# A change to a kernel

A Trainium2 kernel in raw Bass. Each change is traced through the code before it is run; then its result is given, and at the end why.

## The inputs

From the reference program:

~~~python
D_MODEL = 2048
BATCH = 1
SEQ = 256
DEPTH = 1
CHUNK = 64
EPS = 1e-6
N_MOD = 9
D_FF = 5632
SSD_D_INNER = 2048
SSD_HEAD_DIM = 64
SSD_HEADS = SSD_D_INNER // SSD_HEAD_DIM
SSD_GROUPS = 8
SSD_STATE = 128
SSD_CONV = 4
SSD_XBC = SSD_D_INNER + 2 * SSD_GROUPS * SSD_STATE
ATT_HEADS = 16
ATT_KV_HEADS = 4
ATT_HEAD_DIM = 128
ATT_WIDTH = ATT_HEADS * ATT_HEAD_DIM
ATT_KV_WIDTH = ATT_KV_HEADS * ATT_HEAD_DIM
IDX_HEADS = 16
IDX_HEAD_DIM = 64
TOPK_MAX = 256
Q_BLOCK = 128
ALIBI_MAX_BIAS = 8.0
N_BRANCH = 2
IN_SPLITS = (SSD_D_INNER, SSD_XBC, SSD_HEADS, ATT_WIDTH, ATT_KV_WIDTH, ATT_KV_WIDTH,
             IDX_HEADS * IDX_HEAD_DIM, IDX_HEAD_DIM, IDX_HEADS, N_BRANCH * D_MODEL)
D_IN_PROJ = sum(IN_SPLITS)
kernel_name = 'hybrid_ssd_dsa_macaron_block'
~~~

The reference program's inputs, by name, type and shape:

~~~text
x: float32 [1, 256, 2048]
c: float32 [1, 2048]
positions: int32 [1, 256]
w_ada: float32 [1, 2048, 18432]
b_ada: float32 [1, 18432]
norm_ffn1: float32 [1, 2048]
ffn1_w1: float32 [1, 2048, 5632]
ffn1_w3: float32 [1, 2048, 5632]
ffn1_w2: float32 [1, 5632, 2048]
norm_mix: float32 [1, 2048]
w_in: float32 [1, 2048, 14448]
ssd_conv_w: float32 [1, 4, 4096]
ssd_conv_b: float32 [1, 4096]
ssd_dt_bias: float32 [1, 32]
ssd_a_log: float32 [1, 32]
ssd_d: float32 [1, 32]
ssd_norm: float32 [1, 2048]
q_norm: float32 [1, 128]
k_norm: float32 [1, 128]
w_br_ssd: float32 [1, 2048, 2048]
w_br_att: float32 [1, 2048, 2048]
w_out: float32 [1, 2048, 2048]
norm_ffn2: float32 [1, 2048]
ffn2_w1: float32 [1, 2048, 5632]
ffn2_w3: float32 [1, 2048, 5632]
ffn2_w2: float32 [1, 5632, 2048]
~~~

## The kernel

This version passes the check below. Parts that the changes do not touch are left out, as marked.

~~~python
from contextlib import ExitStack
import numpy as np
import concourse.bass as bass
from concourse import mybir
F32 = mybir.dt.float32
F32R = mybir.dt.float32r
I32 = mybir.dt.int32
ALU = mybir.AluOpType
ACT = mybir.ActivationFunctionType
AX = mybir.AxisListType
P = 128
T = 256
HALF = T // P
D = 2048
KT = D // P
FF = 5632
NB = 512
FBLK = FF // NB
QB = D // NB
UNIT = 2 * NB
UPB = KT // 2
RAW = 4
SPLIT = 4
LAG = 3
WIDE = T + 32
SHIFT = slice(T, T + 2)
EPS = 1e-6
CHUNK = 64
N_MOD = 9
ADA_COLS = 1024
ADA_RING = 4
ADA_DEEP = 8
ADA_AHEAD = 6
FEWER_FROM = 18
N_ADA = N_MOD * D // ADA_COLS
# ... lines 36 to 42 stand in the diff
LOOP_FROM = (4, 2)
BLOCKED_FROM = (4, 1)
BLOCKED = tuple(FBLK - 1 - o for o in BLOCKED_FROM)
# ... lines 46 to 52 stand in the diff
GROUPS = 8
Z0 = 0
XS0 = 2048
B0 = 4096
C0 = 5120
DT0 = 6144
Q0 = 6176
K0 = 8224
V0 = 8736
QI0 = 9248
KI0 = 10272
WI0 = 10336
G0 = 10352
HEADS = 16
KVH = 4
HD = 128
IDX_H = 16
TOPK = min(256, T // 4)
NEG = -1.0e30
TAKEN = -3.0e38
MASKED = 1.0e30
class At:
    def __init__(self, n0, per=0, trip=0):
        self.n0, self.per, self.trip = n0, per, trip
    def __add__(self, k):
        return At(self.n0 + k, self.per, self.trip)
    def slot(self, ring):
        assert self.per % ring == 0
        return self.n0 % ring
    def count(self, each=1, plus=0):
        n = self.n0 // each + plus
        if self.per == 0:
            return n
        assert self.per % each == 0
        return self.trip * (self.per // each) + n
def build(nc, x, c, positions, w_ada, b_ada, norm_ffn1, ffn1_w1, ffn1_w3, ffn1_w2, norm_mix, w_in,
          ssd_conv_w, ssd_conv_b, ssd_dt_bias, ssd_a_log, ssd_d, ssd_norm, q_norm, k_norm,
          w_br_ssd, w_br_att, w_out, norm_ffn2, ffn2_w1, ffn2_w3, ffn2_w2, out):
    ctx = ExitStack()
    base = [0]
    origin = (nc.sbuf_base + 63) // 64 * 64
    def place(name, offset, shape, dt=F32):
        return nc.alloc_sbuf_tensor_at(name, [P, *shape], dt, offset=origin + offset)
    def region(size):
        at = base[0]
        base[0] += (size + 31) // 32 * 32
        return at
    KB = 1024
    raw = place("raw", region(RAW * UNIT * 4), [RAW, UNIT])
    w_hi = place("w_hi", region(SPLIT * UNIT * 4), [SPLIT, UNIT], F32R)
    w_lo = place("w_lo", region(SPLIT * UNIT * 4), [SPLIT, UNIT], F32R)
    xT = place("xT", region(2 * KT * T * 4), [2, KT, T], F32R)
    xT_hi, xT_lo = xT[:, 0], xT[:, 1]
    xT_raw = place("xT_raw", base[0] - KT * T * 4, [KT, T])
    at_h = region(16 * KB)
    h = place("h", at_h, [HALF, D])
    at_y = region(16 * KB)
    y = place("y", at_y, [HALF, D])
    vecT = place("vecT", region(114 * 4), [114])
    convT = place("convT", region(128 * 4), [128])
    badaT = place("badaT", region(144 * 4), [144])
    modT = place("modT", region(144 * 4), [144])
    cact = place("cact", region(KT * 4), [KT])
    ident = place("ident", region(P * 4), [P])
    upper = place("upper", region(P * 4), [P])
    ones = place("ones", region(P * 4), [P])
    scale_col = place("scale_col", region(KT * 4), [KT])
    ssum = place("ssum", region(8 * 4), [HALF, QB])
    row_sums = place("row_sums", region(8), [HALF])
    rstd = place("rstd", region(8), [HALF])
    rbase = place("rbase", region(8), [HALF])
    mhalf = place("mhalf", region(8 * 4), [8])
    key_pos = place("key_pos", region(T * 4), [T])
    key_chunk = place("key_chunk", region(T * 4), [T])
    query_pos = place("query_pos", region(8), [HALF])
    query_chunk = place("query_chunk", region(8), [HALF])
    dt_bias = place("dt_bias", region(SSD_H * 4), [SSD_H])
    a_exp = place("a_exp", region(SSD_H * 4), [SSD_H])
    skip = place("skip", region(SSD_H * 4), [SSD_H])
    xs_blk = place("xs_blk", at_h, [BANDS, UNIT // BANDS])
    xs_raw = place("xs_raw", at_h + 4 * KB, [BANDS, UNIT // BANDS])
    kiT = place("kiT", region(T * 4), [T])
# ... lines 135 to 141 stand in the diff
    sp_p = place("sp_p", region(HALF * SSD_H * 4), [HALF, SSD_H])
    acum = place("acum", region(4 * SSD_H * 4), [4, SSD_H])
    q_scale = place("q_scale", region(4), [1])
    y_sum = place("y_sum", region(8), [HALF])
    y_base = place("y_base", region(8), [HALF])
    y_rstd = place("y_rstd", region(8), [HALF])
    h_sum = place("h_sum", region(32), [8])
    h_base = place("h_base", region(32), [8])
    h_rstd = place("h_rstd", region(32), [8])
    top8 = place("top8", region(HALF * 32), [HALF, 8])
    row_max = place("row_max", region(16), [2, HALF])
    row_sum = place("row_sum", region(16), [2, HALF])
    row_inv = place("row_inv", region(16), [2, HALF])
    fold_w = place("fold_w", region((P + 3 * FOLD) * 4), [P + 3 * FOLD])
    fold_tmp = place("fold_tmp", region(FOLD_COLS * 4), [FOLD_COLS])
    at_temp = (base[0] + 2 * P - 1) // (2 * P) * (2 * P)
    ada_raw = place("ada_raw", at_temp, [ADA_RING, ADA_COLS])
    ada_more = place("ada_more", at_temp + 52 * KB, [ADA_DEEP - ADA_RING, ADA_COLS])
    ada_acc = [place("ada_acc0", at_temp + 16 * KB, [ADA_COLS]), place("ada_acc1", at_temp + 40 * KB, [ADA_COLS])]
    silu_a = place("silu_a", at_temp + 20 * KB, [HALF, NB])
    act_tok = place("act_tok", at_temp + 24 * KB, [HALF, NB])
    silu_fm = silu_a[:].rearrange("p s (k t) -> p (s k) t", t=T)
    act_fm = act_tok[:].rearrange("p s (k t) -> p (s k) t", t=T)
    aT_hi = place("aT_hi", at_temp + 28 * KB, [4, T], F32R)
    aT_lo = place("aT_lo", at_temp + 32 * KB, [4, T], F32R)
    act_blk = place("act_blk", at_temp + 64 * KB, [BANDS, UNIT // BANDS])
    aT_raw = place("aT_raw", at_temp + 68 * KB, [BANDS, UNIT // BANDS])
    aT2_hi = place("aT2_hi", at_temp + 56 * KB, [4, T], F32R)
    aT2_lo = place("aT2_lo", at_temp + 60 * KB, [4, T], F32R)
    norm_tmp = place("norm_tmp", at_temp + 20 * KB, [2, 2, T])
    vecs = place("vecs", at_temp + 36 * KB, [P])
    c_row = place("c_row", at_temp + 39 * KB + 64, [P])
    convs = place("convs", at_temp + 36 * KB + 512, [P])
    badas = place("badas", at_temp + 37 * KB, [2, P])
    pos_row = place("pos_row", at_temp + 38 * KB, [T], I32)
    pos_col = place("pos_col", at_temp + 39 * KB, [HALF], I32)
    xs = place("xs", at_temp + 20 * KB, [GROUPS, HALF, T])
    front_fm = place("front_fm", at_temp + 21 * KB, [T])
    ki_tok = place("ki_tok", at_temp + 20 * KB, [HALF, 2, 64])
    zs = place("zs", at_temp + 36 * KB, [GROUPS, HALF, T])
    cum_rows = place("cum_rows", at_temp + 22 * KB, [T])
    cum_spread = place("cum_spread", at_temp + 76 * KB, [2, 4, T])
    yT_hi = place("yT_hi", at_temp + 20 * KB, [KT, T], F32R)
    yT_lo = place("yT_lo", at_temp + 36 * KB, [KT, T], F32R)
    bT = place("bT", at_temp + 52 * KB, [GROUPS, T])
    cT = place("cT", at_temp + 60 * KB, [GROUPS, T])
    qiT = place("qiT", at_temp + 68 * KB, [IDX_H // 2, T])
    oT_hi = place("oT_hi", at_temp + 52 * KB, [KT, T], F32R)
    oT_lo = place("oT_lo", at_temp + 68 * KB, [KT, T], F32R)
    PADW = T + 4
    padded = place("padded", at_y, [2, 4, PADW])
    conv = place("conv", at_y + 9 * KB, [4, T])
    decay = place("decay", at_y, [3, 4, P])
    x_far = place("x_far", at_y + 2 * KB, [4, 64])
    y_far = place("y_far", at_y + 3 * KB, [4, 64])
    cb = place("cb", at_y + 6 * KB, [3, P])
    xdt = place("xdt", at_y + 8 * KB, [HALF, 4, 64])
    yg = place("yg", at_y + 10 * KB, [HALF, T])
    yg2 = place("yg2", at_y + 12 * KB, [HALF, T])
    y_raw_t = place("y_raw_t", at_y + 14 * KB, [BANDS, P])
    qT_hi = place("qT_hi", at_y, [4, T], F32R)
    qT_lo = place("qT_lo", at_h + 4 * KB, [4, T], F32R)
    probs = place("probs", at_y + 4 * KB, [2, HALF, T])
    pT_hi = place("pT_hi", at_y + 8 * KB, [2, 2, T], F32R)
    pT_lo = place("pT_lo", at_y + 12 * KB, [2, 2, T], F32R)
    sg0 = place("sg0", at_h, [HALF, NB])
    sg1 = place("sg1", at_h + 4 * KB, [HALF, NB])
    kT_hi = place("kT_hi", at_h + 8 * KB, [KVH, T], F32R)
    vt_hi = place("vt_hi", at_h + 12 * KB, [HALF, NB], F32R)
    mrg_blk = place("mrg_blk", at_h + 8 * KB, [BANDS, UNIT // BANDS])
    mT_raw = place("mT_raw", at_h + 12 * KB, [BANDS, UNIT // BANDS])
    qn = place("qn", at_temp, [HALF, NB])
    sq = place("sq", at_temp + 4 * KB, [HALF, NB])
    dist = place("dist", at_temp + 8 * KB, [HALF, T])
    score = place("score", at_temp + 10 * KB, [HALF, T])
    banned = place("banned", at_temp + 12 * KB, [HALF, T])
    rel = place("rel", at_temp + 14 * KB, [2, HALF, T])
    kT_lo = place("kT_lo", at_temp + 10 * KB, [KVH, T], F32R)
    vt_lo = place("vt_lo", at_temp + 14 * KB, [HALF, NB], F32R)
    mT_hi = place("mT_hi", at_temp, [4, T], F32R)
# ... lines 222 to 249 left out
    ada_used = sem("ada_used")
# ... lines 251 to 423 left out
    LATE = (43, 16)
# ... lines 425 to 489 left out
    BLOCK = 3 * UPB
    SECOND = 2 * UPB
    PEELED = (len(EARLY), FIRST + SECOND + BLOCK)
    BODY = 2 * BLOCK
    CLOSING = [(9, 0), (9, 1), (10, 0), (10, 1), (9, 2), (10, 2), (9, 3), (10, 3)]
    CLOSING_BANK = (6, 4, 6, 4)
    PIECES_OUT = ((0, 0, NB, 4), (1, 0, NB // 2, 5), (1, NB // 2, NB // 2, 0))
    MIX_CLOSING = [(o - FBLK + QB, q) for o, q in CLOSING]
    mod_cols = lambda chunk: slice(chunk * KT, (chunk + 1) * KT)
    def rows_cols(w, row, cols):
        return w[row:row + 2 * P, cols].rearrange("(k p) n -> p k n", p=P)
    def blocked(o):
        f, i = divmod(o.n0, FBLK)
        return BLOCKED_FROM[f] <= i < FBLK - 1
    def moves_before(o):
        return o - BLOCKED_FROM[0] if o < FBLK else BLOCKED[0] + o - FBLK - BLOCKED_FROM[1]
    def moves(o):
        return o + (moves_before(o.n0) - o.n0)
    def turns(o):
        before = sum(1 for i in range(o.n0) if not blocked(At(i)) and i != FBLK)
        return At(before) if blocked(o) else o + (before - o.n0)
    def span(start, size):
        return slice(start, start + size) if isinstance(start, int) else bass.ds(start, size)
    def ffn_sources(f, first, i):
        w1, w3, w2 = ffn_w[f]
        if first:
            cols = (slice(0, NB), slice(0, NB), slice(NB, 2 * NB))
            return [rows_cols((w1, w3, w1)[w], 2 * P * j, cols[w]) for w in range(3) for j in range(UPB)]
        w2_rows = w2[span(i * NB, NB), :]
        cols = span((i + 1) * NB, NB)
        if isinstance(i, int) and i == 0:
            return [rows_cols(w3, 2 * P * u, cols) for u in range(UPB)] + ffn_w2_sources(w2_rows)
        return ([rows_cols(w1, 2 * P * u, cols) for u in range(UPB)] + ffn_w2_sources(w2_rows)
                + [rows_cols(w3, 2 * P * u, cols) for u in range(UPB)])
    def ffn_w2_sources(w2_rows):
        return [rows_cols(w2_rows, 2 * P * k, slice(q * NB, (q + 1) * NB)) for q in range(QB) for k in range(2)]
    def closing_sources(f):
        w1, w3, w2 = ffn_w[f]
        cols = slice((FBLK - 1) * NB, FBLK * NB)
        quarter = {o: ffn_w2_sources(w2[o * NB:(o + 1) * NB, :]) for o in (FBLK - 2, FBLK - 1)}
        return ([rows_cols(w, 2 * P * u, cols) for w in (w1, w3) for u in range(UPB)]
                + [quarter[o][2 * q + k] for o, q in CLOSING for k in range(2)])
    def mix_source(n):
        b = max(i for i in range(NW) if start[i] <= n)
        return rows_cols(w_in[0], 2 * P * (n - start[b]), slice(WBLOCKS[b][2], WBLOCKS[b][2] + NB))
    def block_sources(w, cols):
        return [rows_cols(w, 2 * P * u, cols) for u in range(UPB)]
    def merge_sources(b, trip):
        sl = (lambda base: slice(base, base + NB)) if b == 0 else (lambda base: bass.ds(trip * NB + (base + NB), NB))
        parts = block_sources(w_in[0], sl(G0)) + block_sources(w_in[0], sl(G0 + D))
        if b:
            parts += ffn_w2_sources(w_out[0][bass.ds(trip * NB, NB), :])
        return parts + block_sources(w_br_ssd[0], sl(0)) + block_sources(w_br_att[0], sl(0))
    def ada_source(e, k):
        return w_ada[0][k * P:(k + 1) * P, span(e * ADA_COLS, ADA_COLS)]
    def ada_slot(m):
        first, merge, ffn2 = ADA_FIRST * KT, ADA_MERGE * KT, ADA_FFN2 * KT
        if m.n0 < first:
            return m.n0 % ADA_DEEP, landed_first(m.n0), None
        if m.n0 < merge:
            return m.n0 % ADA_RING, (m + -first).count(each=ADA_RING, plus=1), m.count(plus=1 - ADA_RING)
        landed = (merge - first) // ADA_RING
        if m.n0 < ffn2:
            return 2 + m.n0 % 2, (m + -merge).count(each=2, plus=landed + 1), m.count(plus=-1)
        slot = m.n0 % ADA_RING
        before = landed + ((ffn2 - merge) // 2 if slot >= 2 else 0)
        return slot, (m + -ffn2).count(each=ADA_RING, plus=before + 1), max(m.n0 + 1 - ADA_RING, ffn2)
    def first_sources_of(m):
        e = set_of(m)
        tile, count = SET_TILES[e]
        each = 4 // count
        k = (m - SET_START[e]) * each
        rows = [w_ada[0][(k + r) * P:(k + r + 1) * P, 0:2 * D].rearrange("p (c n) -> p c n", c=2) for r in range(each)]
        return [row[:, :, tile * P:(tile + count) * P] for row in rows]
    def landed_first(m):
        return sum(4 // SET_TILES[set_of(i)][1] for i in range(m % ADA_DEEP, m + 1, ADA_DEEP))
    def ada_row(slot):
        return ada_raw[:, slot, :] if slot < ADA_RING else ada_more[:, slot - ADA_RING, :]
    def ada_shared(m):
        return sum(1 for i in ADA_SHARE if i < m)
# ... lines 570 to 576 stand in the diff
        elif where == "trip":
            at = [i * 5 // 4 for i in range(ADA_TRIP * KT)]
        elif where == "merge":
            at = [1 + 2 * i for i in range(KT)]
        else:
            at = [1 + i * 7 // 4 for i in range(KT)]
        return at.index(w) if w in at else None
    def light(w):
# ... lines 585 to 591 stand in the diff
            return None
        return MIXED_AT.get(n - MIX if n < FRONT else n - FRONT_END + 2 * UPB)
    BATCHES = ((ADA_FIRST, ADA_MIX), (ADA_MIX, ADA_FFN2), (ADA_FFN2, N_ADA))
    def turn_bank(j):
        return 2 + j % 2
    def norm_base(f):
        return (0, MIX, ffn_base[1])[f]
    def twice(cols):
        return cols.rearrange("p (k o) -> p k o", o=1).broadcast_to((P, KT, 2))
    SECOND_BANKS = (2, 0, 2, 4)
    as2 = lambda t: t.rearrange("p (k n) -> p k n", k=2)
    def by_tokens(t, half):
        return t[:, :, half * P:(half + 1) * P].rearrange("p k (b t) -> p k b t", t=32)
    y_blk = yg[:].rearrange("p s (b n) -> p (s b) n", n=P)
    def y_bands(k):
        return y_raw_t[:].rearrange("p b (k s t) -> p k s b t", s=HALF, t=32)[:, k]
    def y_tokens(t, col):
        return t[:, col, :].rearrange("p (s b t) -> p s b t", s=HALF, t=32)
    def by_bands(half, src=aT_raw):
        return src[:].rearrange("p b (k s t) -> p s k b t", s=HALF, t=32)[:, half]
    block = ctx.enter_context(nc.Block())
    @block.sync
    def _(sp):
        def load_unit(n, source):
            s = n.slot(RAW)
            if n.n0 >= RAW:
                sp.wait_ge(split_ready, n.count(plus=1 - RAW))
            sp.dma_start(as2(raw[:, s, :]), source).then_inc(raw_in[s], 16)
        def load_ada(m, source):
            slot, _, free = ada_slot(m)
            if free is not None:
                sp.wait_ge(ada_used, free)
            sp.dma_start(ada_row(slot), source).then_inc(ada_in[slot], 16)
        sp.dma_start(h[:], x[0].rearrange("(s p) d -> p s d", p=P)).then_inc(x_in, 16)
        for u in range(LATE[0]):
            if u < RAW:
                sp.wait_ge(ada_used, ada_own(FIRST_UNITS_AFTER[u]))
            load_unit(At(u), early_source(u))
        for f in range(2):
            n = ffn_base[f]
            if f == 0:
                peeled = [early_source(u) for u in range(len(EARLY))]
            else:
                peeled = ffn_sources(f, True, 0) + ffn_sources(f, False, 0) + ffn_sources(f, False, 1)
            for u, source in enumerate(peeled):
                if f or u >= LATE[0]:
                    load_unit(At(n + u), source)
                i = ada_unit_after(f, u)
                if i is not None:
                    e, k = divmod(i, KT)
                    e += (ADA_FIRST, ADA_FFN2)[f]
                    if f and i == 0:
                        sp.wait_ge(unit_done, n)
                    load_ada(At(e * KT + k), ada_source(e, k))
            with sp.Fori(0, TRIPS[f]) as trip:
                pair_of_blocks = [source for e in range(2) for source in ffn_sources(f, False, trip * 2 + (LOOP_FROM[f] + e))]
                for u, source in enumerate(pair_of_blocks):
                    load_unit(At(n + PEELED[f] + u, BODY, trip), source)
                    k = ada_unit_after("trip", u)
                    if f == 0 and k is not None:
                        e = ADA_FIRST + ADA_PEELED[0]
                        load_ada(At(e * KT + k, ADA_TRIP * KT, trip), ada_source(trip * ADA_TRIP + (e + k // KT), k % KT))
            pair_of_blocks = ffn_sources(f, False, FBLK - 3) + closing_sources(f)
            for u, source in enumerate(pair_of_blocks):
                load_unit(At(n + PEELED[f] + TRIPS[f] * BODY + u), source)
                k = ada_unit_after("trip", u)
                if f == 0 and k is not None:
                    e = ADA_MIX - ADA_TRIP + k // KT
                    load_ada(At(e * KT + k % KT), ada_source(e, k % KT))
            if f == 1:
                break
            for n in range(MIX, M0):
                for g in range(GROUPS):
                    if n == ssd_start[g] - 2:
                        if g == 0:
                            sp.wait_ge(cum_stored, 16)
                        if g >= 2:
                            sp.wait_ge(seg_bent, g - 1)
                        sp.dma_start(cum_spread[:, g % 2], cum_dram[4 * g:4 * g + 4, :].rearrange("(o r) n -> o r n", o=1)
                                     .broadcast_to((P, 4, T))).then_inc(cum_in[g % 2], 16)
# ... lines 672 to 694 left out
            gate_cols = [slice(base + (QB - 1) * NB, base + QB * NB) for base in (G0, G0 + D)]
# ... lines 696 to 717 left out
    def _(pool):
# ... lines 719 to 723 left out
        nc.gpsimd.affine_select(out=ident[:], in_=ident[:], compare_op=ALU.not_equal, fill=1.0, base=0,
                                pattern=[[1, P]], channel_multiplier=-1).then_inc(consts, 1)
        nc.gpsimd.affine_select(out=upper[:], in_=upper[:], compare_op=ALU.is_ge, fill=0.0, base=0,
                                pattern=[[1, P]], channel_multiplier=-1).then_inc(consts, 1)
        nc.gpsimd.memset(fold_w[:], 0.0).then_inc(fold_w_ready, 1)
        for g in range(P // FOLD):
            pool.wait_ge(fold_w_ready, g + 1)
            nc.gpsimd.affine_select(out=fold_w[:, 3 * FOLD:4 * FOLD], in_=fold_w[:, 3 * FOLD:4 * FOLD],
                                    compare_op=ALU.not_equal, fill=1.0, base=FOLD * g,
                                    pattern=[[1, FOLD]], channel_multiplier=-1).then_inc(fold_w_ready, 1)
# ... lines 734 to 748 left out
        def load_first(m):
# ... lines 750 to 762 left out
            for r, source in enumerate(sources):
                size = ADA_COLS // len(sources)
# ... lines 765 to 830 left out
    def _(act):
# ... lines 832 to 978 left out
        def ffn(f):
# ... lines 980 to 989 left out
            def second(n, o):
# ... lines 991 to 1008 left out
            if f:
                second(At(n0 + FIRST), At(o0))
# ... lines 1011 to 1348 left out
    def _(dve):
# ... lines 1350 to 1370 left out
                nc.vector.scalar_tensor_tensor(out=acc[:], in0=src, scalar=cact[:, k:k + 1], in1=acc[:],
                                               op0=ALU.mult, op1=ALU.add).then_inc(ada_used, 1)
        def ada_acc_of(e):
            return ada_acc[e.n0 % 2 if ADA_FIRST <= e.n0 < ADA_MIX or e.n0 >= ADA_FFN2 else 0]
        def fold(e, which=range(ADA_COLS // FOLD_COLS)):
            parts = ADA_COLS // FOLD_COLS
            blocks = FOLD_COLS // FOLD
            i = max(i for i in range(3) if BATCHES[i][0] <= e.n0)
            at = e + -BATCHES[i][0]
            where = fold_s[:, at.n0, :] if e.per == 0 else fold_s[:, bass.ds(at.trip * at.per + at.n0, 1), :]
            dve.wait_ge(ada_used, At((e.n0 + 1) * KT, e.per * KT, e.trip).count())
            for c in which:
                steps = At(1 + 2 * ((e.n0 - ADA_FIRST) * parts + c), 2 * e.per * parts, e.trip)
                dve.wait_ge(fold_step, steps.count())
                nc.vector.transpose(fold_tmp[:], ada_acc_of(e)[:, c * FOLD_COLS:(c + 1) * FOLD_COLS]).then_inc(fold_step, 1)
                dve.wait_ge(fold_step, steps.count(plus=1))
                dst = where[:, c * blocks:(c + 1) * blocks] if e.per == 0 else where[:, 0, c * blocks:(c + 1) * blocks]
                nc.vector.tensor_reduce(dst, fold_tmp[:].rearrange("p (b r) -> p b r", r=FOLD), AX.X, ALU.add).then_inc(fold_step, 1)
        def mods_out(i, bank):
            e, last = BATCHES[i]
            cols = slice(8 * e, 8 * last)
            dve.wait_ge(fold_summed, i + 1)
            nc.vector.tensor_tensor(modT[:, cols], psum[:, bank, 0:8 * (last - e)], badaT[:, cols],
                                    ALU.add).then_inc(mod_ready, last - e)
        def mod_first(e):
            tile, count = SET_TILES[e]
            def both(t):
                return t[:, 0:2 * KT].rearrange("p (c k) -> p c k", c=2)[:, :, tile:tile + count]
            dve.wait_ge(ada_summed, e + 1)
            nc.vector.tensor_tensor(both(modT), psum[:, 4 + e % 2, 0:2 * count].rearrange("p (c k) -> p c k", c=2),
                                    both(badaT), ALU.add).then_inc(mod_ready, 1)
            dve.wait_ge(mod_ready, e + 1)
            part = slice(tile, tile + count)
            nc.vector.scalar_tensor_tensor(out=scale_col[:, part], in0=modT[:, mod_cols(1)][:, part], scalar=1.0,
                                           in1=vecT[:, KT:2 * KT][:, part], op0=ALU.add, op1=ALU.mult).then_inc(scale_ready, 1)
        nc.vector.memset(fold_tmp[:], 0.0).then_inc(fold_step, 1)
        dve.wait_ge(rows_turned, 1)
        nc.vector.tensor_copy(vecT[:, 0:KT], psum[:, 1, 0:KT]).then_inc(cols_ready, 1)
        def columns():
            dve.wait_ge(rows_turned, 2)
            nc.vector.tensor_copy(vecT[:, KT:114], psum[:, 0, KT:114])
            nc.vector.tensor_copy(convT[:], psum[:, 0, 128:256])
            nc.vector.tensor_copy(badaT[:], psum[:, 0, 256:400]).then_inc(cols_ready, 1)
        def position_rows():
            dve.wait_ge(pos_in, 16 * 5)
            dve.wait_ge(cols_ready, 2)
            nc.vector.tensor_scalar(q_scale[:], vecT[:, 112:113], float(HD ** -0.5), None, ALU.mult).then_inc(q_scale_ready, 1)
            nc.vector.tensor_copy(key_pos[:], pos_row[:])
            nc.vector.tensor_copy(query_pos[:], pos_col[:]).then_inc(pos_ready, 1)
            dve.wait_ge(pos_ready, 1)
            nc.vector.tensor_scalar(pos_row[:], pos_row[:], 6, None, ALU.arith_shift_right)
            nc.vector.tensor_scalar(pos_col[:], pos_col[:], 6, None, ALU.arith_shift_right).then_inc(pos_ready, 1)
            dve.wait_ge(pos_ready, 2)
            nc.vector.tensor_copy(key_chunk[:], pos_row[:])
            nc.vector.tensor_copy(query_chunk[:], pos_col[:]).then_inc(pos_ready, 1)
        def sum_squares(f):
            dve.wait_ge(squares, QB * (f + 1))
            nc.vector.tensor_reduce(row_sums[:], ssum[:], AX.X, ALU.add).then_inc(sums_ready, 1)
        dve.wait_ge(cact_ready, 1)
        def ada_first(m):
            e = set_of(m)
            each = 4 // SET_TILES[e][1]
            k = (m - SET_START[e]) * each
            acc, row = ada_acc[e % 2], ada_row(m % ADA_DEEP)
            dve.wait_ge(first_in[m % ADA_DEEP], landed_first(m) * 16)
            if k == 0:
                if e >= 2:
                    dve.wait_ge(ada_summed, e - 1)
            else:
                dve.wait_ge(ada_used, ada_own(m))
            size = ADA_COLS // each
            for r in range(each):
                cols = slice(r * size, (r + 1) * size)
                if k == 0:
                    ins = nc.vector.tensor_scalar(acc[:, cols], row[:, cols], cact[:, r:r + 1], None, ALU.mult)
                else:
                    ins = nc.vector.scalar_tensor_tensor(out=acc[:, cols], in0=row[:, cols], scalar=cact[:, k + r:k + r + 1],
                                                         in1=acc[:, cols], op0=ALU.mult, op1=ALU.add)
            ins.then_inc(ada_used, 1 + N_SHARE if m == PIECES - 1 else 1)
        peeled = [0, 0]
# ... lines 1451 to 1461 stand in the diff
        def ada_mixed():
            while mixed[0] < done[0]:
                if mixed_step(mixed[0]):
                    e, k, part = mixed_step(mixed[0])
                    if part is None:
                        ada_add(At(e * KT + k), k)
                    else:
                        fold(At(e), (part,))
                mixed[0] += 1
        def scale_out(f, mods):
            dve.wait_ge(mod_ready, mods)
            nc.vector.scalar_tensor_tensor(out=scale_col[:], in0=modT[:, mod_cols((1, 4, 7)[f])], scalar=1.0,
                                           in1=vecT[:, 16 * (f + 1):16 * (f + 1) + KT], op0=ALU.add,
                                           op1=ALU.mult).then_inc(scale_ready, 1)
        def lo(f, j):
            shift = mod_cols((0, 3, 6)[f]).start
            dve.wait_ge(xhi_ready, UPB * f + j + 1)
            if f == 0:
                ins = nc.vector.tensor_tensor(xT_lo[:, 2 * j:2 * j + 2, :], norm_tmp[:, j % 2], xT_hi[:, 2 * j:2 * j + 2, :],
                                              ALU.subtract)
            else:
                for k in range(2):
                    col = 2 * j + k
                    ins = nc.vector.scalar_tensor_tensor(out=xT_lo[:, col, :], in0=norm_tmp[:, j % 2, k, :],
                                                         scalar=modT[:, shift + col:shift + col + 1], in1=xT_hi[:, col, :],
                                                         op0=ALU.add, op1=ALU.subtract)
            ins.then_inc(xlo_ready, 1)
        def norm_first():
            for m in range(PIECES):
                if m not in ADA_SHARE:
                    ada_first(m)
                if m == 2:
                    sum_squares(0)
                if m == 8:
                    columns()
                if m == SPLIT_AFTER[0]:
                    early_step(0)
                if m in SCALE_AFTER:
                    mod_first(SCALE_AFTER.index(m))
                if m in ROWS_AFTER:
                    lo(0, ROWS_AFTER.index(m))
                if m in SPLIT_AFTER[1:]:
                    early_step(SPLIT_AFTER.index(m))
            for n in range(done[0], SUM_LAST + 2):
                early_step(n)
            mod_first(SETS - 1)
            for j in (UPB - 2, UPB - 1):
                lo(0, j)
        def plain_shift(f):
            dve.wait_ge(shift_hi, f)
            nc.vector.tensor_tensor(xu_lo[f][:, :, SHIFT], twice(modT[:, mod_cols(3 * f)]), xu_hi[:, :, SHIFT],
                                    ALU.subtract).then_inc(shift_lo, 1)
        def plain_lo(f, j):
            dve.wait_ge(uhi_ready, UPB * (f - 1) + j + 1)
            nc.vector.tensor_tensor(xu_lo[f][:, 2 * j:2 * j + 2, 0:T], xT_raw[:, 2 * j:2 * j + 2, :],
                                    xu_hi[:, 2 * j:2 * j + 2, 0:T], ALU.subtract).then_inc(ulo_ready, 1)
        def row_copy(f):
            dve.wait_ge(row_ready, f)
            nc.vector.tensor_copy(row_sb[:], psum[:, 4, 0:T]).then_inc(row_copied, 1)
        def plain_scale(f):
            dve.wait_ge(unit_done, norm_base(f) + UPB)
            dve.wait_ge(row_copied, f)
            dst = conv[:] if f == 1 else act_fm
            row = row_sb[:].rearrange("p (o t) -> p o t", o=1).broadcast_to((P, 2, T))
            for i, bank in enumerate((0, 6)):
                nc.vector.tensor_tensor(dst[:, 2 * i:2 * i + 2, :], psum[:, bank:bank + 2, 0:T], row, ALU.mult)
                ins = nc.vector.tensor_copy(shift_sum[:, 2 * i:2 * i + 2].rearrange("p (k o) -> p k o", o=1),
                                            psum[:, bank:bank + 2, T:T + 1])
            ins.then_inc(plain_scaled, 1)
        def row_scale(f, j):
            if j == 0:
                dve.wait_ge(row_ready, f)
            dve.wait_ge(staged, UPB * f + j + 1)
            if j >= 2:
                dve.wait_ge(xlo_ready, UPB * f + j - 1)
            row = psum[:, 4, 0:T].rearrange("p (o t) -> p o t", o=1).broadcast_to((P, 2, T))
            nc.vector.tensor_tensor(norm_tmp[:, j % 2], xT_raw[:, 2 * j:2 * j + 2, :], row, ALU.mult).then_inc(xm_ready, 1)
        def norm(f):
            first = norm_base(f)
            sub_units(first + 1)
            sum_squares(f)
            dve.wait_ge(sums_ready, f + 1)
            nc.vector.tensor_scalar(rbase[:], row_sums[:], 1.0 / D, EPS, ALU.mult, ALU.add).then_inc(row_mean, 1)
            sub_units(first + 6)
            plain_lo(f, UPB - 2)
            plain_lo(f, UPB - 1)
            sub_units(first + 7)
            row_copy(f)
            row_scale(f, 0)
            row_scale(f, 1)
            for j in range(UPB):
                lo(f, j)
                if j + 2 < UPB:
                    row_scale(f, j + 2)
                sub_units(first + j + 7)
                if j == 5:
                    plain_scale(f)
                if f == 1:
                    ada_mixed()
                else:
                    ada_peeled(1)
        def prod(o, n, bank=2):
            dve.wait_ge(unit_done, n.count())
            dve.wait_ge(silu_ready, o.count(plus=1))
            if o.n0 == FBLK + 1:
                dve.wait_ge(alo_ready, o.n0)
            elif o.n0 and not blocked(o + -1):
                dve.wait_ge(act_turned, turns(o).count())
            nc.vector.tensor_tensor(act_tok[:], silu_a[:], psum[:, bank:bank + HALF, :], ALU.mult).then_inc(prod_ready, 1)
        def turn_bands(o):
            dve.wait_ge(prod_ready, o.count(plus=1))
            for half in range(HALF):
                ins = nc.vector.transpose(act_blk[:].rearrange("p c (k s t) -> p s k c t", s=HALF, t=32)[:, half],
                                          act_tok[:, half, :].rearrange("p (k c t) -> p k c t", c=BANDS, t=32))
            ins.then_inc(act_blocked, 1)
        def moved_lo(o):
            dve.wait_ge(ahi_ready, o.count(plus=1))
            for half in range(HALF):
                ins = nc.vector.tensor_tensor(by_tokens(aT_lo, half), by_bands(half), by_tokens(aT_hi, half), ALU.subtract)
            ins.then_inc(alo_ready, 1)
        def act_lo(o, bank=4, hi=aT_hi, lo=aT_lo):
            dve.wait_ge(ahi_ready, o.count(plus=1))
            nc.vector.tensor_tensor(lo[:], psum[:, bank:bank + 2, :].rearrange("p b (k t) -> p (b k) t", k=2),
                                    hi[:], ALU.subtract).then_inc(alo_ready, 1)
        def y_add(o, q, n, banks=(6, 4, 6, 4)):
            bank = banks[q]
            dve.wait_ge(unit_done, n.count())
            if o.n0 in (0, Y_MIX, Y_ADDS[1]) or o.per:
                dve.wait_ge(y_zero, 1 if o.n0 < Y_MIX else 2 if o.n0 < Y_ADDS[1] else 3)
            if o.n0:
                dve.wait_ge(y_added, o.count())
            cols = slice(q * NB, (q + 1) * NB)
            nc.vector.tensor_tensor(y[:, :, cols], psum[:, bank:bank + HALF, :], y[:, :, cols], ALU.add).then_inc(y_added, 1)
        def add_kept(count):
            i, last, bank = ADDED[count]
            dve.wait_ge(unit_done, last + 1)
            dve.wait_ge(part_kept, i + 1)
            if count >= 2 and i < 2:
                dve.wait_ge(part_added, i + 1)
            nc.vector.tensor_tensor(kept(i), psum[:, bank:bank + HALF, :], kept(i), ALU.add).then_inc(part_added, 1)
            return i
        def prod_kept(o, i, count):
            dve.wait_ge(part_added, count)
            dve.wait_ge(silu_ready, o + 1)
            dve.wait_ge(act_turned, o)
# ... lines 1607 to 1612 stand in the diff
                if n - (2 if count == 0 else 3) == last:
                    add_kept(count)
                    if count >= 2 and KEPT[i][0] == "w3":
                        prod_kept(KEPT[i][1], i, count + 1)
            if EARLY[n - 3][0] == "w2" and EARLY[n - 3][2] % 2 == 1:
                w, block, u = EARLY[n - 3]
                y_add(At(block * QB + u // 2), u // 2, At(n - 2), SECOND_BANKS if block == 0 else W2_BANKS)
            if n - 2 in TURN_AT:
                o = TURN_AT.index(n - 2)
                act_lo(At(o), TURN_BANK[o])
            if n == len(EARLY) - UPB:
                position_rows()
        def ffn(f):
            n0 = ffn_base[f]
            o0 = f * FBLK
            if f == 0:
                for n in range(done[0], len(EARLY)):
                    early_step(n)
            else:
                for u in range(FIRST):
                    sub_units(n0 + u + 1)
                    ada_peeled(f)
                    if u == 2 * UPB + 2:
                        prod(At(o0), At(n0 + 2 * UPB))
                    if u == 2 * UPB + 5:
                        dve.wait_ge(ahi_ready, o0 + 1)
                        nc.vector.tensor_tensor(aT_lo[:], act_fm, aT_hi[:], ALU.subtract).then_inc(alo_ready, 1)
            def second(n, o, adds):
                for u in range(SECOND):
                    sub_units(n.n0 + u + 1)
                    ada_peeled(f)
                    if u == 10:
                        prod(o + 1, n + UPB, 4)
                    if u == 11:
                        turn_bands(o + 1)
                    if u in (12, 14):
                        q = (u - 12) // 2
                        y_add(adds + q, q, n + (UPB + 2 * q + 2), SECOND_BANKS)
            def later_set(w, ada):
                k = ada_unit_after("trip", w)
                if k is not None:
                    ada_add(At(ada.n0 * KT + k, ada.per * KT, ada.trip), k % KT)
                if w in FOLD_AT and (ada.per or w not in range(39, 48)):
                    later, part = FOLD_AT[w]
                    fold(ada + later, (part,))
                if not ada.per and w in FOLD_LAST:
                    fold(ada + 1, FOLD_LAST[w])
            def hidden(n, o, adds, w0=0, ada=None, after_second=False):
                for u in range(BLOCK):
                    if n.per:
                        sub(n + u)
                    else:
                        sub_units(n.n0 + u + 1)
                        if ada is None:
                            ada_peeled(f)
                    if ada:
                        later_set(w0 + u, ada)
                    if after_second and u in (0, 2):
                        q = 2 + u // 2
                        y_add(At(Y_ADDS[f] + q), q, n + (2 * q + 2 - UPB), SECOND_BANKS)
                    if u == 2 and not after_second:
                        prod(o, n)
                    if u == 2 and blocked(o) and not after_second:
                        turn_bands(o)
                    if u == MOVED_AT and blocked(o):
                        moved_lo(o)
                    if u == 7 and not blocked(o):
                        act_lo(o)
                    if u in (12, 14, 16, 18):
                        q = (u - 12) // 2
                        y_add(adds + q, q, n + (UPB + 2 * q + 2))
            if f:
                second(At(n0 + FIRST), At(o0), At(Y_ADDS[f]))
                hidden(At(n0 + FIRST + SECOND), At(o0 + 1), At(Y_ADDS[f] + QB), after_second=True)
            with dve.Fori(0, TRIPS[f]) as trip:
                piece = At(ADA_FIRST + ADA_PEELED[0], ADA_TRIP, trip)
                for e in range(2):
                    hidden(At(n0 + PEELED[f] + e * BLOCK, BODY, trip), At(o0 + LOOP_FROM[f] + e, 2, trip),
                           At(Y_ADDS[f] + (LOOP_FROM[f] + e) * QB, 2 * QB, trip), e * BLOCK, piece if f == 0 else None)
            done[0] = n0 + PEELED[f] + TRIPS[f] * BODY
# ... lines 1693 to 2055 left out
        def mixer():
# ... lines 2057 to 2143 left out
            for u in range(4 * UPB):
# ... lines 2145 to 2148 left out
                if u >= 4 * UPB - ADA_COLS // FOLD_COLS:
                    fold(At(e), (u - 4 * UPB + ADA_COLS // FOLD_COLS,))
# ... lines 2151 to 2173 left out
    def _(pe):
# ... lines 2175 to 2206 left out
        def sum_folds(i, bank):
            e, last = BATCHES[i]
            n = last - e
            pe.wait_ge(fold_w_ready, P // FOLD + 1)
            pe.wait_ge(fold_step, 1 + 2 * (ADA_COLS // FOLD_COLS) * (last - ADA_FIRST))
            for g in range(P // FOLD):
                part = fold_s[:, 0:n, :].rearrange("p e (j g) -> p g (e j)", g=P // FOLD)[:, g, :]
                ins = nc.tensor.matmul(psum[:, bank, 0:8 * n], fold_w[:, (3 - g) * FOLD:(3 - g) * FOLD + P], part,
                                       start=g == 0, stop=g == P // FOLD - 1)
# ... lines 2216 to 2351 left out
        def ffn(f):
# ... lines 2353 to 2367 left out
            def second(n, o, adds):
# ... lines 2369 to 2402 left out
            if f:
                second(At(n0 + FIRST), At(o0), At(Y_ADDS[f]))
# ... lines 2405 to 2423 left out
            for i, (block, q) in enumerate(CLOSING):
# ... lines 2425 to 2437 left out
                for k in range(2):
# ... lines 2439 to 2446 left out
                    if i == 1 and k == 0:
                        pe.wait_ge(mod_ready, (ADA_MIX, N_ADA)[f])
# ... lines 2449 to 2756 left out
~~~

## The check

Each version is built for the chip and then run in the instruction-level simulator with its race detector on. The run must end, and the outputs must be finite and agree with the reference within bounds. A version can fail by a data race, a semaphore race, a deadlock, NaN or inf, wrong values, a read of memory that it has not written, or a refusal by the build. The simulator fills memory that was never written with NaN and refuses most reads of bytes that still belong to an earlier tile.

## Change 1, to the kernel above

~~~diff
--- before.py
+++ after.py
@@ -36,7 +36,7 @@
 ADA_FIRST = 4
 ADA_SHARE = (1, 4, 7)
 N_SHARE = len(ADA_SHARE)
-ADA_PEELED = (0, 2)
+ADA_PEELED = (2, 2)
 ADA_TRIP = 2
 FOLD = 32
 FOLD_COLS = 256
@@ -46,7 +46,7 @@
 BANDS = P // 32
 TRIPS = tuple((FBLK - 1 - o) // 2 - 1 for o in LOOP_FROM)
 ADA_MIX = ADA_FIRST + ADA_PEELED[0] + ADA_TRIP * (TRIPS[0] + 1)
-ADA_MIXED = 3
+ADA_MIXED = 1
 ADA_MERGE = ADA_MIX + ADA_MIXED
 ADA_FFN2 = ADA_MERGE + QB - 1
 SSD_H = 32
@@ -135,7 +135,7 @@
     wi = place("wi", region(HALF * IDX_H * 4), [HALF, IDX_H])
     dt = place("dt", region(HALF * SSD_H * 4), [HALF, SSD_H])
     dta = place("dta", region(HALF * SSD_H * 4), [HALF, SSD_H])
-    fold_s = place("fold_s", base[0], [6, ADA_COLS // FOLD])
+    fold_s = place("fold_s", base[0], [8, ADA_COLS // FOLD])
     sp_v = place("sp_v", region(HALF * SSD_H * 4), [HALF, SSD_H])
     sp_e = place("sp_e", region(HALF * SSD_H * 4), [HALF, SSD_H])
     sp_s = place("sp_s", region(HALF * SSD_H * 4), [HALF, SSD_H])
@@ -570,7 +570,7 @@
     def ada_own(m):
         return m - ada_shared(m)
     def ada_at(f, i):
-        return LATE[f] + (i * 5 // 4 if f == 0 else i * 3 // 2)
+        return LATE[f] + (i * 2 if f == 0 else i * 3 // 2)
     def ada_unit_after(where, w):
         if where in (0, 1):
             at = [ada_at(where, i) for i in range(ADA_PEELED[where] * KT)]
@@ -585,7 +585,7 @@
         return w % UPB not in ((3, 4, 5) if w <= 5 * UPB else (0, 6, 7)) if w < 9 * UPB else w == 9 * UPB + 1 or w % UPB in (0, 3, 5, 6)
     MIXED_STEPS = [(ADA_MIX + i, k, None) if k < KT else (ADA_MIX + i, None, k - KT)
                    for i in range(ADA_MIXED) for k in range(KT + ADA_COLS // FOLD_COLS)]
-    MIXED_AT = dict(zip([w for w in range(UPB + 6, 16 * UPB) if light(w)], MIXED_STEPS))
+    MIXED_AT = dict(zip([w for w in range(UPB + 6, 16 * UPB) if light(w)][::2], MIXED_STEPS))
     assert len(MIXED_AT) == len(MIXED_STEPS)
     def mixed_step(n):
         if n in FRONT_UNITS:
@@ -1451,11 +1451,12 @@
         def ada_peeled(f):
             while peeled[f] < ADA_PEELED[f] * KT and done[0] > ffn_base[f] + ada_at(f, peeled[f]):
                 e, k = divmod(peeled[f], KT)
+                second = e == ADA_PEELED[f] - 1
                 e += (ADA_FIRST, ADA_FFN2)[f]
                 ada_add(At(e * KT + k), k)
-                if e == N_ADA - 1 and 1 <= k <= ADA_COLS // FOLD_COLS:
+                if second and 1 <= k <= ADA_COLS // FOLD_COLS:
                     fold(At(e - 1), (k - 1,))
-                if e == N_ADA - 1 and k == KT - 1:
+                if second and k == KT - 1:
                     fold(At(e))
                 peeled[f] += 1
         mixed = [MIX]
@@ -1607,6 +1608,7 @@
             nc.vector.tensor_tensor(act_tok[:], silu_a[:], kept(i), ALU.mult).then_inc(prod_ready, 1)
         def early_step(n):
             sub_units(n + 1)
+            ada_peeled(0)
             if n - 3 == at_unit["w3", 0, 7]:
                 prod(At(0), At(n - 2), RESIDENT["w3", 0])
             for count, (i, last, bank) in enumerate(ADDED):
~~~

### Trace

1. The hunks in order:
- `ADA_PEELED` goes from (0, 2) to (2, 2). This moves two weight sets into the first FFN's peeled units and touches `ada_raw`, `ada_acc`, `ada_in` and `ada_used`.
- `ADA_MIXED` goes from 3 to 1, which alters the set ranges.
- `fold_s` grows from 6 to 8 rows over the `sp_*` tiles.
- `ada_at(0, i)` becomes `LATE[0] + 2*i`.
- `MIXED_AT` takes every second light unit.
- `ada_peeled` folds by `second` instead of `e == N_ADA - 1`.
- `early_step` calls `ada_peeled(0)`.

2. Constants.
- `FBLK` = 11, so `TRIPS` = ((11-1-4)//2-1, (11-1-2)//2-1) = (2, 3).
- `ADA_MIX` = 4+2+2*3 = 12, where it was 10. `ADA_MERGE` = 13 as before, and `ADA_FFN2` = 16 as before. `N_ADA` = 18.
- `BATCHES` = (4,12), (12,16), (16,18).
- The sets are 4, 5 peeled; 6..9 in two trips; 10, 11 closing; 12 mixed; 13..15 merge; 16, 17 peeled in FFN 2. Each is covered once.

3. Does `fold_s` fit, and what does it cover?
- Rows are 1024/32 = 32 floats, so 8 rows are 1024 bytes. Before, 6 rows were 768.
- `sp_v`, `sp_e`, `sp_s` and `sp_p` are 2*32*4 = 256 bytes each, so the tile ends exactly at the end of `sp_p`. `acum` is not touched.
- Batch 0 uses rows 0..7, trip 1 of the loop reaching rows 4 and 5, and closing reaching 6 and 7.
- Batch 1 uses rows 0..3 only, fewer than the six before. So `sp_p` is shared only with batch 0.
- `sum_folds(0)` reads those rows on the PE, and `mods_out` waits `fold_summed` before the mixer's scales exist. The writes of `sp_p` are left out. By its name it belongs to the mixer's softplus.

4. Batch widths. `sum_folds` writes `psum[:, bank, 0:64]`, which is 256 bytes, inside one bank. `mods_out` reads 64 columns, adds `badaT[:, 32:96]` and increments `mod_ready` by 8. The PE waits `mod_ready` for `ADA_MIX` = 12. If the first phase gives 4, the total is 12. `sum_folds` waits `fold_step` for 1+2*4*8 = 65, and eight sets of four parts with two increments after the memset give 65. The counts agree.

5. Are all peeled adds and loads issued?
- `ada_at(0, i)` gives 43, 45, 47, ..., 75 for i = 16, and 105 for i = 31.
- The peeled list must hold w1 and w3 for blocks 0..4 and w2 for blocks 0..3, because the loop's first block takes w1, w3 of block 5 and w2 of block 4. That is 80+32 = 112 units, so 105 is inside.
- SP finds every i through `ada_unit_after(0, u)`. The branch `if where in (0, 1)` already serves 0.
- DVE: `early_step(n)` brings `done[0]` to n+1, so at n = 43 the test 44 > 43 holds and add 0 is issued. At n = 105, add 31 is issued. None is lost before the loop.

6. Ring slots and waits at the switch.
- Load 0 is m = 64, slot 0, landed (0//4)+1 = 1, and waits `ada_used` >= 61.
- The first phase takes 64 pieces in total: tiles sum to 16, and each tile costs 4 pieces. The DVE's last one increments by 1+3, so 61 is reached only with the whole phase (60, then 64).
- The last first-phase users of rows 0..3 are m = 56..59, so they are finished.
- m = 68, slot 0 again, waits 65, which is the add of m = 64.
- The loop starts at e = 6: m = 96, `landed` = 32//4+1 = 9, and 32 loads over four slots are 8 each. Closing starts at m = 160. Merge starts at m = 208 with `landed` = 36 per slot, unchanged.

7. Can SP block the unit stream for ever?
- At unit 43+2i SP waits for `ada_used` >= 61+i, thus for add i-4, which DVE places at unit 35+2i. That unit has been loaded eight units earlier, so the steady case closes.
- The first case is tighter. SP stands after unit 43 until all 64 pieces are used. DVE reaches the last piece only if no `early_step` inside the `for m in range(PIECES)` loop needs unit 44 or later.
- `SPLIT_AFTER` is left out. If its length stayed below 44, no cycle arises. The name `LATE` and the load loop `range(LATE[0])` suggest that 43 was set for this, but the printed lines do not prove it.

8. Could an add run before the last set is summed?
- `norm_first` runs `early_step` up to `SUM_LAST + 1` before `mod_first(SETS - 1)`. If that passes n = 43, set 4 writes `ada_acc[0]`.
- With four first sets the last is set 3 in `ada_acc[1]`, and set 2 in `ada_acc[0]` was waited for by `mod_first(2)`. So `ada_acc[0]` is free.
- Set 5 writes `ada_acc[1]` at unit 75, after `mod_first(3)` has waited `ada_summed`. The k = 0 wait inside `ada_add` is left out.

9. The fold schedule in `ada_peeled`.
- Local e = 1 sets `second`, then e becomes 5. After k = 1..4, `fold(At(4), (k-1,))` runs. It waits `ada_used` >= 80, and 82 is reached at k = 1.
- Steps are 1, 3, 5, 7. After k = 15, `fold(At(5))` waits 96 and takes steps 9..15. The loop's set 6 takes 17.
- `fold_tmp` reuse is ordered by those waits. For f = 1, local e = 1 is set 17 = `N_ADA - 1`, the old condition exactly.

10. Memory under the peeled adds.
- `ada_raw` takes 0..16 KB of the temporary area, `ada_acc0` 16..20 KB, and `ada_acc1` 40..44 KB.
- `silu_a`, `act_tok`, `aT_hi` and `aT_lo` sit at 20..36 KB, and the vectors and positions at 36..39.6 KB. Nothing printed for the first FFN overlaps.
- The place of `kept(i)` is left out. Early kept parts live beside the first phase, which already owns these bytes. Later ones could in principle use them.

11. `MIXED_AT`.
- Light units from 14: two in 14..15, fifteen in 16..39, one at 40, five in 41..47, fifteen in 48..71, then 29 up to 127. That is 67, and every second gives 34.
- There are 20 steps, so the assert holds. The last is index 38, w = 72, well before the merge.
- The fold of set 12 goes to row 0 at index 32 and after, later than the old index 16. A mixer use of `sp_v` ahead of the old fold stays ahead. `ada_acc_of(12)` is buffer 0, free of earlier sets after set 10's fold.
- Merge rows are 13-12 = 1..3.

12. Weighing. All counts, slots, rows and wait values that are printed agree, and new names have owners. The riskiest access is SP's load of m = 64 into `ada_raw` slot 0 after unit 43. `sp.wait_ge(ada_used, free)` with 61 closes it against first-phase readers. What stays open is hidden: `SPLIT_AFTER` against 43 (a hang) and where `kept` lies (a race). Neither is supported by a printed line, so the forecast is a pass.

Verdict before the run: it passes the check (chance of passing: 75 in 100).

### Result

The version passed the check. It also gave the right result on a Trainium2 chip.

## Why change 1 passed

A near version failed with a data race:

~~~text
RaceCondition: Single-core race (core 0)
WRITE(ada_raw_102) without proper synchronization with prior op READ(xu_lo1_172) which is PE instruction #3379, but this WRITE is only synchronized with PE instructions through #3359. The current op is SDMA packets on HWDGE queue of SP (qSPDynamicHW) engines 0,1,2,3,4,5,6,7,8,9,10,11,12,13,14,15 (#402 on engine 0).
Prior Instruction I-14651 :  PE Matmult out=[dt.float32@psum_set+3584:[[4096, 128], [1, 258]]] in=[dt.float32r@xu_lo1_172_set+576:[[4608, 128], [1, 258]], dt.float32r@w_hi_50_set+1408:[[4096, 128], [1, 128]]] start_tensor_calc=False stop_tensor_calc=False tile_size=(128, 128) tile_position=(0, 0) 
[cut]
~~~

From that version to this one:

~~~diff
--- before.py
+++ after.py
@@ -586,5 +586,5 @@
     MIXED_STEPS = [(ADA_MIX + i, k, None) if k < KT else (ADA_MIX + i, None, k - KT)
                    for i in range(ADA_MIXED) for k in range(KT + ADA_COLS // FOLD_COLS)]
-    MIXED_AT = dict(zip([w for w in range(UPB, 16 * UPB) if light(w)][::2], MIXED_STEPS))
+    MIXED_AT = dict(zip([w for w in range(UPB + 6, 16 * UPB) if light(w)][::2], MIXED_STEPS))
     assert len(MIXED_AT) == len(MIXED_STEPS)
     def mixed_step(n):
~~~

The easiest place to break is the first mixed load: SP writes `ada_raw` while PE may still read `xu_lo1` for the first mixer units. The `MIXED_AT` line keeps this right through its start, `UPB + 6`. With `UPB` = 8 the first load follows unit 14, as in the kernel before the change; `[::2]` only spaces the later ones out.

The near version started at `UPB`, so its first load followed unit 8. The message names the pair: an SP DMA writing `ada_raw`, and PE #3379 reading `xu_lo1`, with the DMA synchronized only through #3359. The read has 258 columns, `T + 2`, and starts at element 576 = 2 × `WIDE`, so it belongs to the plain product with its shift columns.

`load_ada` waits only on `ada_used`, which counts DVE adds. Any order against PE must come from waits such as `split_ready` in `load_unit`, which lets SP run only a few units ahead. Six more units likely carry that chain past the last plain read of the bytes that this load writes; the placement of `xu_lo1` and the other waits of the chain are not printed.

The deciding rule comes from the message: a DMA write must be ordered after every earlier read of its bytes. The DMA page agrees that such waits happen on the issuing sequencer before dispatch. The version's chip run gave the right result; the near version on a chip is not run.

The trace in hindsight. The forecast was right. The counts in steps 2 to 6, 9 and 11 recount correctly, among them 65 for `fold_step`, 61 for the first reload, and 67 light units giving 34 slots for 20 steps.

The trace did not reach the place where the near version failed. Step 11 took 14 as the start and tested only the count and the fold, never what PE still reads under `ada_raw` there.

Step 7 rested on the unseen `SPLIT_AFTER`, step 8 on the unseen k = 0 wait, step 10 on the unseen place of `kept`, and step 3 on a guess from the name `sp_p`. The pass settles the hang for this build and shows no race in the simulated run.

To carry over. When prefetches into a buffer that shares bytes with another operand are rescheduled, check the first load's position against the last reader on every engine, not only against the buffer's own consumer count. Here the start of the unit range, not the stride, carried that order.
